# A change to a kernel

A Trainium2 kernel in raw Bass. Each change is traced through the code before it is run; then its result is given, and at the end why.

## The inputs

From the reference program:

~~~python
D_MODEL = 1024
BATCH = 1
SEQ = 256
DEPTH = 1
MEM_LEN = 256
MOBA_HEADS = 8
MOBA_HEAD_DIM = 64
MOBA_BLOCK = 256
MOBA_TOPK = 3
MOBA_Q_CHUNK = 32
RET_HEADS = 4
RET_QK_DIM = 128
RET_V_DIM = 128
RET_CHUNK = 128
ROPE_BASE = 10000.0
MEM_HEADS = 4
MEM_HEAD_DIM = 128
REL_BUCKETS = 32
REL_MAX_DIST = 2048
D_FF = 2816
CONV_WIDTH = 3
EPS = 1e-6
NEG_INF = -1e30
MOBA_W = MOBA_HEADS * MOBA_HEAD_DIM
RET_QK_W = RET_HEADS * RET_QK_DIM
RET_V_W = RET_HEADS * RET_V_DIM
MEM_W = MEM_HEADS * MEM_HEAD_DIM
IN_SIZES = (MOBA_W, MOBA_W, MOBA_W, RET_QK_W, RET_QK_W, RET_V_W, RET_V_W, MEM_W, D_MODEL, D_MODEL, D_MODEL)
IN_SPLIT_AT = tuple(int(s) for s in np.cumsum(IN_SIZES)[:-1])
D_IN = int(sum(IN_SIZES))
DEPTH_2 = 2
CHUNK = 64
RMS_EPS = 1e-6
M_HEADS = 4
M_HEAD_DIM = D_MODEL // 4
M_WIDTH = M_HEADS * M_HEAD_DIM
CONV_K = 4
P_GROUPS = 4
P_WINDOWS = (2, 4, 8, 16)
P_GROUP_DIM = D_MODEL // 4
P_WIDTH = P_GROUPS * P_GROUP_DIM
A_OUT_IN = M_WIDTH + P_WIDTH
C_HEADS = 8
def setup_inputs(seed=0):
    out = dict(first_inputs(seed))
    for name, value in second_inputs(seed + 1).items():
        if name != "x":
            out[name + "_2"] = value
    return out
def setup_inputs(seed=0):
    import zlib
    import numpy as np
    out = dict(_drawn_inputs(seed))
    spreads = {}
    factors = {'g_mix': 2.688,
     'ret_gn_gain': 5.795,
     'g_mem': 8.0,
     'g_ffn': 2.864,
     'conv_b': 2.73,
     'a_conv_b_2': 4.038,
     'a_head_norm_g_2': 7.662,
     'a_skip_2': 8.0,
     'c_norm_g_2': 8.0,
     'c_q_norm_g_2': 8.0,
     'c_kv_norm_g_2': 8.0,
     'c_qn_g_2': 8.0,
     'c_kn_g_2': 8.0}
    for name, (base, spread) in spreads.items():
        noise = np.random.default_rng([zlib.crc32(name.encode()), seed]).standard_normal(out[name].shape)
        drawn = base * np.exp(spread * noise) if base else spread * noise
        out[name] = jnp.asarray(drawn.astype(out[name].dtype))
    for name, factor in factors.items():
        out[name] = (out[name] * factor).astype(out[name].dtype)
    return out
~~~

## The kernel

This version passes the check below. Parts that the changes do not touch are left out, as marked.

~~~python
from contextlib import ExitStack
import numpy as np
import concourse.bass as bass
from concourse import mybir
F32 = mybir.dt.float32
F32R = mybir.dt.float32r
I32 = mybir.dt.int32
ALU = mybir.AluOpType
ACT = mybir.ActivationFunctionType
AX = mybir.AxisListType.X
P = 128
D = 1024
S = 256
T = S // P
KB = D // P
PIECE = 2048
RING = 3
EPS = 1e-6
SEED = float(0x5f3759df - (1 << 30) - (1 << 22))
NEG = -1e30
FF = 2816
FB = FF // P
# ... lines 23 to 28 stand in the diff
    ("wout", 4, 2, "res"), ("up", 22, 22, "dve"), ("down", 11, 2, "res"),
    ("xp", 4, 2, "dve"), ("zp", 4, 4, "dve"), ("pool", 1, 4, "dve"), ("xm", 4, 4, "dve"),
    ("om", 4, 2, "act"), ("zm", 4, 4, "dve"), ("wv", 1, 2, "act"), ("wq", 1, 4, "act"),
    ("wk", 1, 4, "act"), ("aout", 8, 2, "res"),
    ("cu", 4, 2, "act"), ("ukv", 2, 4, "act"), ("uq", 3, 3, "act"), ("cz", 4, 2, "dve"),
# ... lines 34 to 37 left out
def plan():
# ... lines 39 to 41 left out
    for name, np_, nc_, owner in PHASES:
        first[name] = (at, len(chunks))
        for c in range(nc_):
# ... lines 45 to 49 left out
            elif name in ("down", "aout", "cout"):
                end, inside = at + np_ - 1, False
            elif name in CROSSED:
# ... lines 53 to 60 left out
def p0(name):
    return FIRST[name][0]
def c0(name):
    return FIRST[name][1]
# ... lines 65 to 103 left out
LATE_SPLIT = (p0("up"), p0("xp") - 1, p0("xp"), p0("xp") + 1, p0("cu") - 1, p0("cu"), p0("cu") + 1)
PARTED = p0("cu") + 3
JOBS = [head_at(n) for n in range(MOBA0, MEM0 + MEM_H)]
def job(kind, h):
    return JOBS.index((kind, h))
SMAX = [j for j in range(len(JOBS)) if JOBS[j][0] != "ret"]
TURNED = [j for j in range(len(JOBS)) if JOBS[j][0] != "moba" or JOBS[j][1] % 2 == 0]
def program(nc, ins, out):
    ctx = ExitStack()
    with ctx:
        def sb(name, shape, dt=F32):
            return ctx.enter_context(nc.sbuf_tensor(name, shape, dt))
        def sem(name):
            return ctx.enter_context(nc.semaphore(name))
        def overlay(size, *groups):
            made = []
            for group in groups:
                with ExitStack() as own:
                    made.append([own.enter_context(nc.sbuf_tensor(*g)) for g in group])
            sb(f"overlay_{groups[0][0][0]}", [P, size // 4], F32)
            return made
# ... lines 125 to 136 stand in the diff
            [("sq", [P, 2, T, 2, 512], F32)])
        [[tok], [hthi, htlo, gbuf, ubuf, gfin],
         [ybhi, yblo, om, xmhi, xmlo, zm, xc], [_1, _2, _3, q_ml, k_ml],
         [_4, _5, _6, wsum_p, _20, zp, xpc, wsum],
         [cz, qn_c, qp_c, kn_c, v_c, kpe, cu, cqhi, cqlo], [_7, _8, _9, _10, _11, _12, ohi, olo]] = overlay(
            57344,
            [("tok", [P, 14, T, 512], F32)],
            [("hthi", [P, FB, S], F32R), ("htlo", [P, FB, S], F32R),
             ("gbuf", [P, 2, 2, S], F32), ("ubuf", [P, 2, 2, S], F32), ("gfin", [P, D], F32)],
            [("ybhi", [P, KB, S], F32R), ("yblo", [P, KB, S], F32R), ("om", [P, T, D], F32),
             ("xmhi", [P, KB, S], F32R), ("xmlo", [P, KB, S], F32R), ("zm", [P, KB, S], F32),
             ("xc", [P, KB, S], F32)],
            [("f1", [P, PIECE], F32), ("f2", [P, PIECE], F32), ("f3", [P, PIECE], F32),
             ("q_ml", [P, KB, S], F32), ("k_ml", [P, KB, S], F32)],
            [("f4", [P, PIECE], F32), ("f5", [P, PIECE], F32), ("f6", [P, PIECE], F32),
             ("wsum_p", [P, 2, 2, PAD + S], F32), ("f20", [P, PIECE - 4 * (PAD + S)], F32), ("zp", [P, KB, S], F32),
             ("xpc", [P, KB, PAD + S], F32), ("wsum", [P, 2, 2, PAD + S], F32)],
# ... lines 154 to 160 left out
        [[xn], [qk_t, prob]] = overlay(
# ... lines 162 to 164 left out
        [[bias, decay, rcos, rsin, onehot, brows], [dm, icnt, _21, mtri, mmla, invf, _13, rows, csin, ccos, ang, kpr]] = overlay(
# ... lines 166 to 168 left out
            [("dm", [P, ML_H, TRI], F32), ("icnt", [P, 4, POOL_W], F32), ("under_mtri", [P, 448], F32),
             ("mtri", [P, S], F32), ("mmla", [P, TRI], F32),
             ("invf", [P, 32], F32), ("under_rows", [P, ML_H, P], F32),
# ... lines 172 to 183 left out
        rrow = sb("rrow", [P, S])
# ... lines 185 to 191 left out
        wgate = sb("wgate", [P, KB, 8])
        wghi = sb("wghi", [P, KB, 8], F32R)
        wglo = sb("wglo", [P, KB, 8], F32R)
# ... lines 195 to 198 left out
        qss = sb("qss", [P, T, MLA_H])
        kpss = sb("kpss", [P, T])
        rqk = sb("rqk", [P, 2, T, MLA_H])
        pe_k2 = pe_t[:, :, :].rearrange("p a (b m) -> p a b m", b=2)
        def pe_k(h):
# ... lines 204 to 210 stand in the diff
        s_lo = sem("lo_ready")
        s_mm = sem("piece_multiplied")
        s_part = sem("chunk_in_piece_multiplied")
        s_emptied = {"act": sem("chunk_emptied_by_act"), "dve": sem("chunk_emptied_by_dve"),
                     "res": sem("residual_added")}
        s_res = s_emptied["res"]
# ... lines 217 to 258 left out
        s_ot, s_ohi, s_olo, s_cz, s_co, s_out = (sem(n) for n in (
            "mla_o_turned", "mla_o_hi", "mla_o_lo", "mla_z_multiplied", "mla_out_multiplied", "out_ready"))
        s_lpt, s_kz = sem("mla_pe_turned"), sem("mla_pe_zeroed")
        s_lt, s_ltq, s_ltp, s_ls, s_lse, s_lx, s_lp, s_lpe, s_lo_, s_ln = (sem(n) for n in (
            "mla_turned", "mla_qk_copied", "mla_pe_copied", "mla_scored", "mla_biased", "mla_probs",
# ... lines 264 to 269 stand in the diff
        s_md = sem("max_rows_moved")
        s_mskip = sem("ml_skip_scaled")
        s_memset = sem("memset")
        s_store = sem("out_stored")
        rows_out = nc.dram_tensor("bias_row", (MOBA_H, TRI), F32, kind="Internal").ap()
        m_rows = nc.dram_tensor("max_rows", (ML_H, S), F32, kind="Internal").ap()
# ... lines 276 to 280 left out
        def wait_chunk(eng, c):
            _, _, piece, part = CHUNKS[c]
            if part is None:
                eng.wait_ge(s_mm, piece + 1)
            else:
                eng.wait_ge(s_part, part)
        def chunk_free(eng, c):
            if c >= 0:
                eng.wait_ge(s_emptied[CHUNKS[c][0]], CHUNKS[c][1])
        FOUR = [c0(name) + n for name in ("pool", "wq", "wk") for n in (2, 3)]
        def bank(c, t=0):
            return G[2 * (c % 2) + (1 if c in FOUR else t)]
# ... lines 293 to 295 left out
        DEST = {"yr": (x1hi, x1lo, 4), "ym": (x0hi, x0lo, 4), "merged": (x0hi, x0lo, 0),
                "ffn": (x1hi, x1lo, 0), "ml": (x0hi, x0lo, 0), "mla": (x0hi, x0lo, 0),
# ... lines 298 to 328 left out
        def out_bank(t, h):
            return G[2 * ((c0("cz") + t) % 2) + h]
# ... lines 331 to 335 left out
        def rs_col(name, t):
            n = 2 * SUMS.index(name) + t
            return rstd[:, n:n + 1]
        block = ctx.enter_context(nc.Block())
        @block.sync
        def _(sp):
            def memory(n):
                sp.dma_start(memt[:, 2 * n:2 * n + 2, :].rearrange("p k s -> p (k s)"),
                             ins["memt"][:, n * 2 * S:n * 2 * S + 2 * S]).then_inc(s_memt[n], 16)
# ... lines 345 to 365 left out
            sp.dma_start(xt[:, 0:4, :].rearrange("p k s -> p (k s)"), ins["xt"][:, 0:4 * S]).then_inc(s_xt[0], 16)
            next_piece(4)
            sp.dma_start(xt[:, 4:8, :].rearrange("p k s -> p (k s)"), ins["xt"][:, 4 * S:8 * S]).then_inc(s_xt[1], 16)
# ... lines 369 to 386 left out
        def _(pe):
            mm = nc.tensor.matmul
            def passes(o, xh, xl, wh, wl, start, stop):
                mm(o, xh, wh, start=start, stop=False)
                mm(o, xh, wl, start=False, stop=False)
                return mm(o, xl, wh, start=False, stop=stop)
            def passes_t(o, xh, xl, wh, wl, start, stop):
                mm(o, wh, xh, start=start, stop=False)
                mm(o, wh, xl, start=False, stop=False)
                return mm(o, wl, xh, start=False, stop=stop)
            def piece_ready(p):
                pe.wait_ge(s_lo, p + 1)
            def tokens_piece(p, xh, xl, kbs, banks, width, first, last, mid=None):
                r = p % RING
                for t in range(T):
                    ts = slice(t * P, t * P + P)
                    for j, kb in enumerate(kbs):
                        ws = slice(j * width, (j + 1) * width)
                        i = passes(banks[t][:, 0:width], xh[:, kb, ts], xl[:, kb, ts],
                                   whi[:, r, ws], wlo[:, r, ws],
                                   first and j == 0, last and j == len(kbs) - 1)
                    if t == 0 and mid:
                        mid()
                return i
            def channels_block(r, xh, xl, kbs, off, stride, o):
                for j, kb in enumerate(kbs):
# ... lines 413 to 418 stand in the diff
                for i in which:
                    for t in ts:
                        if name in ("ffn", "mla"):
                            wait_residual(pe, TURNED_FROM[name], i // 2, t)
                        if name == "ml":
# ... lines 424 to 429 left out
                    if name == "merged":
                        chunk_free(pe, c0("br") + 4 + i // 2)
                    if name == "ckv":
                        chunk_free(pe, c0("cu"))
                    if name == "cq":
                        chunk_free(pe, c0("cu") + 1)
                    if base + i >= 1:
                        pe.wait_ge(s_tlo, base + i if name in ("yr", "ym") else base)
                    if name == "mla":
                        pe.wait_ge(s_mya, ML_H)
# ... lines 440 to 448 left out
            def row_tile(n):
                pe.wait_ge(s_diag, n)
                for t in range(T):
                    i = mm(A[0][:, t * P:t * P + P], ones[:, :], junk[:, t * P:t * P + P], start=True, stop=True)
                i.then_inc(s_rm, 1)
            def crossed_channels(p, name, i_):
                c = c0(name) + i_ % 2
                if i_ < 2:
                    chunk_free(pe, c - 2)
                r = p % RING
                for b in range(4):
                    for j in range(4):
                        kb = 4 * (i_ // 2) + j
                        ws = slice(j * 512 + b * P, j * 512 + b * P + P)
                        i = passes_t(bank(c, b // 2)[:, b % 2 * S:b % 2 * S + S], x0hi[:, kb, :], x0lo[:, kb, :],
                                     whi[:, r, ws], wlo[:, r, ws], kb == 0 and b % 2 == 0, kb == KB - 1 and b % 2 == 1)
                return i
            def crossed_piece(p, name, i_, width, mid=None):
                c = c0(name) + i_ % 2
                if i_ < 2:
                    chunk_free(pe, c - 2)
                r = p % RING
                for t in range(T):
                    ts = slice(t * P, t * P + P)
                    for j in range(4):
                        kb = 4 * (i_ // 2) + j
                        ws = slice(j * width, j * width + width)
                        i = passes(bank(c, t)[:, 0:width], x0hi[:, kb, ts], x0lo[:, kb, ts],
                                   whi[:, r, ws], wlo[:, r, ws], kb == 0, kb == KB - 1)
# ... lines 478 to 482 left out
            def k_major(p, name, i_, h, t, src, first, last):
                ts = slice(t * P, t * P + P)
                for j, (xh, xl, kb) in enumerate(src):
                    ws = slice(j * D + h * 512, j * D + h * 512 + 512)
                    i = passes(bank(c0(name) + h, t)[:, :], xh[:, kb, ts], xl[:, kb, ts],
                               whi[:, p % RING, ws], wlo[:, p % RING, ws], first and j == 0, last and j == 1)
# ... lines 489 to 498 left out
            def last_two(p, name, i_):
# ... lines 500 to 508 left out
                i.then_inc(s_mm, 1)
                turn("ml" if name == "down" else "mla", (0, 1))
                for t in range(T):
                    i = k_major(p + 1, name, i_ + 1, 1, t, b, False, True)
                    i.then_inc(*((s_kt, 1) if t == 0 else (s_mm, 1)))
            def first_two_up(p):
# ... lines 515 to 527 left out
                for n in range(2):
# ... lines 529 to 532 left out
                    i.then_inc(s_mm, 1)
            def half_block(p, n, b, kb):
                r = (p + n) % RING
                ws = slice(b * P + kb * 2 * P, b * P + kb * 2 * P + P)
# ... lines 537 to 627 left out
            def head_weigh(p):
# ... lines 629 to 645 left out
                else:
                    pe.wait_ge(s_jpe, SMAX.index(j) + 1)
# ... lines 648 to 655 left out
            def rel_rows():
# ... lines 657 to 659 left out
                mm(A[3][0:MOBA_H, 0:TRI], relb[0:33, :], onehot[0:33, :], start=True, stop=True).then_inc(s_rb, 1)
# ... lines 661 to 666 left out
            def gate_shift():
                pe.wait_ge(s_gg, 1)
                mm(A[1][0:4, S:2 * S], ident[0:8, 4:8], rows[0:8, 0, :], start=True, stop=True).then_inc(s_gt, 1)
# ... lines 670 to 694 left out
            def ml_step(p):
# ... lines 696 to 698 left out
                pe.wait_ge(s_mp, min(e, ML_H))
# ... lines 700 to 783 left out
            def z_unit(e, mid=None):
# ... lines 785 to 792 left out
                for j in range(4):
# ... lines 794 to 796 left out
                    ws = slice(j * 512, j * 512 + 512)
                    i = passes(bank(c, t)[:, :], x0hi[:, kb, ts], x0lo[:, kb, ts], whi[:, p % RING, ws],
                               wlo[:, p % RING, ws], kb == 0, kb == KB - 1)
                if t == 1:
                    i.then_inc(s_mm, 1)
            def out_unit(e, mid=None):
# ... lines 803 to 810 left out
                for h in range(2):
                    if h and mid:
                        mid()
                    for j in range(2):
                        kb = 2 * i_ + j
                        ws = slice(j * D + h * 512, j * D + h * 512 + 512)
# ... lines 817 to 820 left out
                if t == 1 and i_ < 3:
                    i.then_inc(s_mm, 1)
# ... lines 823 to 847 left out
            def first_pieces():
                for p in range(4):
                    o = [bank(p // 2, t) for t in range(T)]
                    for half in range(2):
# ... lines 852 to 856 left out
                        for t, kb, ws in order_:
                            mm(o[t][:, :], x1hi[:, kb, t * P:t * P + P], whi[:, p % RING, ws], start=kb == 0, stop=False)
                        pe.wait_ge(s_lo if half else s_lo0, p + 1)
                        for t, kb, ws in order_:
                            mm(o[t][:, :], x1hi[:, kb, t * P:t * P + P], wlo[:, p % RING, ws], start=False, stop=False)
                        pe.wait_ge(s_inlo, pair + 1)
                        for t, kb, ws in order_:
                            i = mm(o[t][:, :], x1lo[:, kb, t * P:t * P + P], whi[:, p % RING, ws], start=False,
                                   stop=kb == KB - 1)
                    i.then_inc(s_mm, 1)
            keep_awake()
            first_pieces()
            for p in range(4, Z0):
# ... lines 870 to 895 left out
                if p in (p0("up") + 1, p0("down") + 10, p0("aout") + 7):
                    continue
# ... lines 898 to 905 left out
                elif name in CROSSED:
# ... lines 907 to 909 left out
                elif (name, i_) == ("up", 0):
                    first_two_up(p)
                    continue
                elif (name, i_) in (("down", 9), ("aout", 6)):
                    last_two(p, name, i_)
                    continue
                elif name in ("memkv", "qkv", "z", "om"):
                    xh, xl = (x1hi, x1lo) if name == "memkv" else (x0hi, x0lo)
                    c = c0(name) + i_ // 2
                    if i_ % 2 == 0:
                        chunk_free(pe, c - 2)
                    i = tokens_piece(p, xh, xl, range(4 * (i_ % 2), 4 * (i_ % 2) + 4),
                                     (bank(c, 0), bank(c, 1)), 512, i_ % 2 == 0, i_ % 2 == 1)
                elif name == "br":
# ... lines 924 to 926 left out
                            pe.wait_ge(s_yalo, 4)
                        else:
                            pe.wait_ge(s_tlo, sum(fills(("yr", "ym")[i_ // 2 - 1])[:2]))
                    chunk_free(pe, c - 2)
                    xh, xl = (x0hi, x0lo) if i_ >= 4 else (x1hi, x1lo)
# ... lines 932 to 937 stand in the diff
                    chunk_free(pe, c - (4 if name == "xm" and i_ < 2 else 2))
                    for b in range(2):
                        i = channels_block(r, xh, xl, range(KB), b * P, 2 * P,
                                           bank(c)[:, b * S:b * S + S])
                elif name in ("down", "aout"):
                    c = c0(name)
                    src = k_source(name, i_)
                    for h in range(2):
                        if i_ == 0:
                            chunk_free(pe, c - 2 + h)
                        for t in range(T):
                            i = k_major(p, name, i_, h, t, src, i_ == 0, False)
                elif name in ("pool", "wq", "wk"):
                    for g in range(4):
                        c = c0(name) + g
                        chunk_free(pe, c - (2 if g < 2 and name != "wk" else 4))
                        if name == "pool":
                            pe.wait_ge(s_mixlo, g + 1)
                            xh, xl = x1hi, x1lo
                        else:
                            pe.wait_ge(s_xclo, 4)
                            xh, xl = x1hi, x1lo
                        for d in range(2):
                            i = channels_block(r, xh, xl, (2 * g, 2 * g + 1), g * 512 + d * P, S,
                                               bank(c)[:, d * S:d * S + S])
# ... lines 963 to 968 left out
                elif name == "wv":
                    pe.wait_ge(s_xmlo, 4)
                    for pair in range(2):
                        c = c0(name) + pair
                        chunk_free(pe, c - 2)
                        for t in range(T):
                            for h in (2 * pair, 2 * pair + 1):
                                for j in range(2):
                                    ws = slice(h * 512 + j * S, h * 512 + j * S + S)
                                    o = bank(c, t)[:, (h % 2) * S:(h % 2) * S + S]
                                    ts = slice(t * P, t * P + P)
                                    i = passes(o, xmhi[:, 2 * h + j, ts], xmlo[:, 2 * h + j, ts],
                                               whi[:, r, ws], wlo[:, r, ws], j == 0, j == 1)
                        if pair == 0:
                            i.then_inc(s_part, 1)
                elif name == "uq":
                    c = c0(name) + i_
                    chunk_free(pe, c - 2)
                    for t in range(T):
                        ts = slice(t * P, t * P + P)
                        for j in range(3):
                            ws = slice(j * 512, j * 512 + 512)
                            i = passes(bank(c, t)[:, :], cqhi[:, 2 + j, ts], cqlo[:, 2 + j, ts],
                                       whi[:, r, ws], wlo[:, r, ws], j == 0, j == 2)
                elif name == "ukv":
                    for n in range(2):
                        c = c0(name) + 2 * i_ + n
                        chunk_free(pe, c - 2)
                        for t in range(T):
                            ts = slice(t * P, t * P + P)
                            for j in range(2):
                                ws = slice(j * D + n * 512, j * D + n * 512 + 512)
                                i = passes(bank(c, t)[:, :], cqhi[:, j, ts], cqlo[:, j, ts],
                                           whi[:, r, ws], wlo[:, r, ws], j == 0, j == 1)
                        if n == 0:
                            i.then_inc(s_part, 1)
                i.then_inc(s_mm, 1)
            mla_tail()
        @block.scalar
        def _(act):
# ... lines 1009 to 1013 left out
            def split(p):
# ... lines 1015 to 1017 left out
                if p >= RING:
                    act.wait_ge(s_mm, p - RING + 1)
                nc.scalar.copy(whi[:, p % RING, :], raw[:, p % RING, :]).then_inc(s_hi, 1)
# ... lines 1021 to 1040 left out
            def square(name, h, t):
# ... lines 1042 to 1047 left out
                dst = xn[:, t, c] if name in ("ffn", "mla") else sq[:, int(name == "ml"), t, h, :]
# ... lines 1049 to 1051 left out
            def row_copy(n):
                act.wait_ge(s_rm, n)
                nc.scalar.copy(rrow[:, :], A[0][:, 0:S]).then_inc(s_rrow, 1)
# ... lines 1055 to 1113 left out
            def split_half(p, h):
                r = p % RING
                act.wait_ge(s_piece[r] if h or p >= 2 else s_half_piece[p], 16 * (p // RING + 1))
                if p >= RING:
                    act.wait_ge(s_mm, p - RING + 1)
                nc.scalar.copy(whi[:, r, h * D:h * D + D], raw[:, r, h * D:h * D + D])\
                    .then_inc(s_hi if h else s_hi0, 1)
            def turn_hi(name, which):
                base, _, kbs = fills(name)
                hi, _, d0 = DEST[name]
                act.wait_ge(s_mm, FREE[name])
                for i in which:
                    if i == 2 and name in FREE_2:
                        act.wait_ge(s_mm, FREE_2[name])
# ... lines 1128 to 1138 left out
            def rel_copy():
                act.wait_ge(s_rb, 1)
                nc.scalar.copy(brows[0:MOBA_H, :], A[3][0:MOBA_H, 0:TRI]).then_inc(s_rbs, 1)
# ... lines 1142 to 1146 left out
            def head_act(p):
                if head_at(p - 2) and head_at(p - 2)[0] != "ret":
# ... lines 1149 to 1152 left out
                    nc.scalar.copy(prob_t[:, n % 2, 0:w], A[2][:, 0:w]).then_inc(s_jpe, 1)
                if head_at(p - 3) and head_at(p - 3)[0] == "moba" and head_at(p - 3)[1] % 2:
                    h = head_at(p - 3)[1]
                    act.wait_ge(s_yo, h // 2 + 1)
                    act.wait_ge(s_mm, p0("qkv"))
                    nc.scalar.copy(x1hi[:, h // 2, :], A[3][:, 0:S]).then_inc(s_yahi, 1)
# ... lines 1159 to 1176 left out
            def ml_act(p):
# ... lines 1178 to 1188 left out
                for h in {3: (0,), 4: (1,), 5: (2, 3)}.get(e, ()):
                    act.wait_ge(s_mya, h + 1)
                    act.wait_ge(s_mm, p0("aout"))
# ... lines 1192 to 1200 left out
            def xc_act(p):
# ... lines 1202 to 1210 left out
                if 0 <= i < 4:
                    act.wait_ge(s_silu, i + 1)
                    if i == 0:
                        act.wait_ge(s_mm, p0("xm"))
# ... lines 1215 to 1258 left out
            def z_tanh(n):
                act.wait_ge(s_csqr, 4)
                act.wait_ge(s_mm, Z0 + 2 * n + 2)
# ... lines 1262 to 1265 left out
            def mla_o_hi(h):
                act.wait_ge(s_ot, h + 1)
                if h == 0:
                    act.wait_ge(s_mm, Z0)
                nc.scalar.activation(ohi[:, h, :], A[0][:, 0:S], ACT.Copy, scale=0.5).then_inc(s_ohi, 1)
            def mla_pe_copies(k):
                act.wait_ge(s_lpt, k + 1)
                src = A[2 if k == 1 else 3]
                nc.scalar.copy(pe_q[:, k, 0:S], src[:, 0:S])
                nc.scalar.copy(pe_k(2 * k)[0:64, :], src[0:64, S:2 * S])
                nc.scalar.copy(pe_k(2 * k + 1)[64:128, :], src[64:128, S:2 * S]).then_inc(s_ltp, 1)
            def mla_tail():
# ... lines 1278 to 1281 left out
                for e in range(14):
# ... lines 1283 to 1286 left out
                    if 2 <= e < MLA_H + 2:
                        act.wait_ge(s_lp, e - 1)
                        nc.scalar.copy(prob_t[:, e % 2, 0:TRI], A[2][:, 0:TRI]).then_inc(s_lpe, 1)
# ... lines 1290 to 1304 left out
            def empty(p, late):
                for c, (owner, number, end, part) in enumerate(CHUNKS):
                    if end != p:
                        continue
                    name = [n for n, *_ in PHASES if c0(n) <= c][-1]
                    if late != (name in ("up", "xm", "zp", "zm")):
                        continue
# ... lines 1312 to 1316 left out
                    if name in ("up", "xm", "zp", "zm"):
                        chunk_free(act, c)
                    if name in ("memkv", "qkv", "z"):
                        slot = {"memkv": (8, 9), "qkv": range(8), "z": (10, 11, 12, 13, 1, 2)}[name][n]
                        if (name, n) == ("qkv", GR):
                            for t in range(T):
                                i = nc.scalar.activation(tok[:, 11, t, :], bank(c, t)[:, :], ACT.Tanh,
                                                         scale=hrstd[:, HALF["mix"], t:t + 1])
                            i.then_inc(s_tanh, 1)
                            continue
                        if n == 0 and name != "z":
                            act.wait_ge(s_rs, RS[{"memkv": "mem", "qkv": "mix"}[name]])
                        if name == "z" and n == 1:
                            chunk_free(act, c0("qkv") + GR)
# ... lines 1331 to 1334 left out
                        for t in range(T):
                            if name == "z":
                                done = nc.scalar.activation(tok[:, slot, t, :], bank(c, t)[:, :], ACT.Tanh,
                                                            scale=hrstd[:, HALF["mix"], t:t + 1])
                            else:
                                done = nc.scalar.activation(tok[:, slot, t, :], bank(c, t)[:, :], ACT.Copy,
                                                            scale=rs_col("mem" if name == "memkv" else "mix", t))
                    elif name == "up":
                        kind, i = n % 2, n // 2
# ... lines 1344 to 1349 stand in the diff
                                                     bias=pcol("conv_b", blk), scale=pcol("conv_w", 88 + blk))
                        o.then_inc(s_cv, 1)
                    elif name == "xm":
                        for b in range(2):
                            blk = 2 * n + b
                            nc.scalar.activation(xc[:, blk, :], prob[:, n % 2, b * S:b * S + S], ACT.Identity,
                                                 bias=pcol("a_conv_b", blk), scale=pcol("a_conv_w", 24 + blk))
                        nc.scalar.copy(xmhi[:, 2 * n:2 * n + 2, :].rearrange("p k s -> p (k s)"),
                                       prob[:, n % 2, :]).then_inc(s_cv, 1)
                    elif name in ("zp", "zm"):
                        dst, z = prob_t, (zp if name == "zp" else zm)
                        if n >= 2:
                            act.wait_ge(s_zd, (0 if name == "zp" else 4) + n - 1)
                        nc.scalar.activation(dst[:, n % 2, :],
                                             z[:, 2 * n:2 * n + 2, :].rearrange("p k s -> p (k s)"),
                                             ACT.Tanh, scale=0.5).then_inc(s_tanh, 1)
                    elif name == "om":
# ... lines 1367 to 1369 left out
                        for t in range(T):
                            done = nc.scalar.activation(om[:, t, n * 512:n * 512 + 512], bank(c, t)[:, :],
                                                        ACT.Tanh, scale=hrstd[:, HALF["ml"], t:t + 1])
                    elif name == "wv":
                        for t in range(T):
                            done = nc.scalar.copy(v_ml[:, t, 2 * n:2 * n + 2, 0:S],
                                                  bank(c, t)[:, :].rearrange("p (h d) -> p h d", d=S))
                    elif name in ("wq", "wk"):
                        dst = (q_ml if name == "wq" else k_ml)[:, 2 * n:2 * n + 2, :]
                        if name == "wq" and n == 0:
                            act.wait_ge(s_mm, p0("wv") + 1)
                        done = nc.scalar.activation(dst.rearrange("p k s -> p (k s)"), bank(c)[:, :],
                                                    ACT.Copy, scale=1.0 if name == "wq" else 1.0 / 16)
                    elif name == "cu":
# ... lines 1384 to 1386 left out
                        for t in range(T):
                            done = nc.scalar.activation(cu[:, t, a:a + CUW[n]], bank(c, t)[:, 0:CUW[n]],
                                                        ACT.Copy, scale=rs_col("mla", t))
                    elif name == "uq":
                        if n == 0:
                            act.wait_ge(s_rs, RS["cq"])
                        dst = (qp_c[:, :, :, :], qn_c[:, :, 0:4, :], qn_c[:, :, 4:8, :])[n]
                        for t in range(T):
                            done = nc.scalar.activation(dst[:, t].rearrange("p h d -> p (h d)"), bank(c, t)[:, :],
                                                        ACT.Copy, scale=rs_col("cq", t))
                    elif name == "ukv":
                        if n == 0:
                            act.wait_ge(s_rs, RS["ckv"])
                        dst = (kn_c, kn_c, v_c, v_c)[n][:, :, 4 * (n % 2):4 * (n % 2) + 4, :]
                        for t in range(T):
                            done = nc.scalar.activation(dst[:, t].rearrange("p h d -> p (h d)"), bank(c, t)[:, :],
                                                        ACT.Copy, scale=rs_col("ckv", t))
                    if owner == "act":
                        done.then_inc(s_emptied["act"], 1)
# ... lines 1406 to 1412 left out
            split_half(1, 0)
            input_hi("mem", (3,))
            split_half(1, 1)
            act.dma_start(relb[0:32, :], ins["rel_bias"]).then_inc(s_rel, 16)
            act.dma_start(onehot[:, :], ins["onehot"]).then_inc(s_onehot, 16)
# ... lines 1418 to 1423 stand in the diff
                elif p not in LATE_SPLIT and p > 0:
                    split(p + 2)
                empty(p - 1, True)
                if p == 2:
                    act.dma_start(xres[:, :, :].rearrange("p t d -> p (t d)"), ins["x"]).then_inc(s_x, 16)
# ... lines 1429 to 1442 left out
                if p == 20:
                    act.wait_ge(s_gat, 16)
                    nc.scalar.copy(wghi[:, :, :], wgate[:, :, :]).then_inc(s_gh, 1)
# ... lines 1446 to 1453 left out
                if p == p0("up"):
                    act.dma_start(gfin[:, :], ins["gfin"]).then_inc(s_gfin, 16)
                    for dst, src in ((icnt[:, :, :].rearrange("p g s -> p (g s)"), "icnt"),
                                     (mtri[:, :], "mtri"), (mmla[:, :], "mmla"), (invf[:, :], "invf")):
                        act.dma_start(dst, ins[src]).then_inc(s_c2, 16)
                gates_act(p)
                i = p - p0("up")
                if 3 < i < 25 and i % 2 == 0:
                    act.wait_ge(s_h, (i - 2) // 2)
                    k = i - 4
                    nc.scalar.copy(hthi[:, k:k + 2, :], ubuf[:, (k // 2) % 2, :, :]).then_inc(s_hhi, 1)
# ... lines 1465 to 1470 left out
                if p0("zp") <= p < p0("pool"):
                    b = p - p0("zp")
                    act.wait_ge(s_mixm, b + 1)
                    nc.scalar.copy(x1hi[:, 2 * b:2 * b + 2, :], xpc[:, 2 * b:2 * b + 2, PAD:PAD + S]).then_inc(s_mixhi, 1)
                if p == p0("pool") + 1:
                    for g in range(4):
                        chunk_free(act, c0("pool") + g)
                        nc.scalar.copy(ybhi[:, 2 * g:2 * g + 2, :].rearrange("p k s -> p (k s)"),
# ... lines 1479 to 1488 left out
        def _(dve):
# ... lines 1490 to 1500 left out
            def split(p):
# ... lines 1502 to 1504 left out
                V.tensor_tensor(wlo[:, p % RING, :], raw[:, p % RING, :],
                                whi[:, p % RING, :].bitcast(F32), ALU.subtract).then_inc(s_lo, 1)
# ... lines 1507 to 1534 left out
            def summed(name):
                dve.wait_ge(s_ss, SUMS.index(name) + 1)
# ... lines 1537 to 1561 left out
            def residual(name, h, t):
# ... lines 1563 to 1568 left out
                V.tensor_tensor(x, bank(c, t)[:, :], x, ALU.add).then_inc(s_res, 1)
# ... lines 1570 to 1639 left out
            def tanh_gate(name, n):
                dve.wait_ge(s_tanh, (1 if name == "zp" else 5) + n + 1)
                dst, th = (zp if name == "zp" else zm), prob_t
# ... lines 1643 to 1665 left out
            def pool_dve(p):
# ... lines 1667 to 1670 left out
                if p0("zp") <= p < p0("pool"):
                    b = p - p0("zp")
                    dve.wait_ge(s_mixhi, b + 1)
                    V.tensor_tensor(x1lo[:, 2 * b:2 * b + 2, :], xpc[:, 2 * b:2 * b + 2, PAD:PAD + S],
                                    x1hi[:, 2 * b:2 * b + 2, :].bitcast(F32), ALU.subtract).then_inc(s_mixlo, 1)
# ... lines 1676 to 1797 left out
            def gates_dve(p):
                q = p - p0("xp")
                if q == 4:
                    dve.wait_ge(s_gm, 1)
                    dve.wait_ge(s_rrow, 2)
                    V.tensor_tensor(rows[0:8, 0, :], A[1][0:8, 0:S], rrow[0:8, :], ALU.mult).then_inc(s_gg, 1)
# ... lines 1804 to 1903 left out
            def mla_pe_k():
                sq = junk[:, 0:P].rearrange("p (t d) -> p t d", t=T)
# ... lines 1906 to 1978 left out
            def z_gate(n):
# ... lines 1980 to 1983 left out
                i.then_inc(s_emptied["dve"], 1)
            def mla_tail():
# ... lines 1986 to 1988 left out
                for e in range(14):
                    if e in (3, 7):
                        dve.wait_ge(s_emptied["dve"], CHUNKS[c0("cz") + (e - 3) // 4][1])
# ... lines 1992 to 2021 left out
            def empty(p):
                for c, (owner, number, end, part) in enumerate(CHUNKS):
                    if end != p or owner != "dve":
                        continue
# ... lines 2026 to 2028 left out
                    if name == "qkv":
                        dve.wait_ge(s_tanh, 1)
                        for t in range(T):
                            i = V.scalar_tensor_tensor(tok[:, 6, t, :], tok[:, 11, t, :], 1.0, bank(c, t)[:, :],
                                                       ALU.add, ALU.mult)
                    elif name == "br":
                        br, half_ = divmod(n, 2)
                        zs = ((10, 11), (12, 13), (1, 2))[br][half_]
                        chunk_free(dve, c0("z") + 2 * br + half_)
                        for t in range(T):
                            i = V.scalar_tensor_tensor(tok[:, zs, t, :], tok[:, zs, t, :], 1.0, bank(c, t)[:, :],
# ... lines 2040 to 2044 left out
                    elif name == "xp":
# ... lines 2046 to 2049 left out
                        for t in range(T):
                            k = 4 * n + 2 * t
                            i = V.tensor_tensor(xpc[:, k:k + 2, PAD:PAD + S],
                                                bank(c, t)[:, :].rearrange("p (b s) -> p b s", b=2),
                                                rrow[:, :].unsqueeze(1).broadcast_to([P, 2, S]), ALU.mult)
                    elif name in ("up", "xm", "zp", "zm"):
                        if n == 0 and name == "up":
                            dve.wait_ge(s_rrow, 1)
                        if n >= 2 and name in ("up", "xm"):
                            dve.wait_ge(s_tap if name == "up" else s_tapx, n - 1)
                        dst = {"up": lambda: u_up[:, n % 2, :, :],
# ... lines 2061 to 2066 stand in the diff
                        dve.wait_ge(s_zd, n + 1)
                        for b in range(2):
                            blk = 2 * n + b
                            i = V.scalar_tensor_tensor(ybt[:, n, b * S:b * S + S], bank(c)[:, b * S:b * S + S],
                                                       hc(4 + blk), zp[:, blk, :], ALU.mult, ALU.mult)
                    i.then_inc(s_emptied["dve"], 1)
# ... lines 2073 to 2082 left out
            for p in range(Z0):
# ... lines 2084 to 2089 left out
                if p >= ML0 + ML_H:
# ... lines 2091 to 2095 left out
                elif p == 1:
                    split_half(3, 0)
                    split_half(3, 1)
                elif p not in LATE_SPLIT and p > 0 and p != p0("pool"):
                    split(p + 2)
                head_divide(p)
                if p < ML0 + ML_H:
# ... lines 2103 to 2146 left out
        def _(pool):
# ... lines 2148 to 2160 left out
            pool.dma_start(scratch.rearrange("h (p n) -> h p n", p=P),
                           rows_out.unsqueeze(1).broadcast_to([MOBA_H, P, TRI])).then_inc(s_rbd, 16)
# ... lines 2163 to 2213 left out
            pool.dma_start(m_rows, rows[0:ML_H, 2, :]).then_inc(s_md, 16)
            pool.wait_ge(s_md, 16)
            pool.dma_start(dm[:, :, 0:S], m_rows.unsqueeze(0).broadcast_to([P, ML_H, S])).then_inc(s_md, 16)
# ... lines 2217 to 2222 left out
            Q.tensor_tensor(dm[:, :, S:TRI], dm[:, :, S:TRI],
                            mtri[:, 0:P].unsqueeze(1).broadcast_to([P, ML_H, P]), ALU.add).then_inc(s_mw, 1)
            pool.wait_ge(s_mm, p0("zm") + 4)
            Q.memset(v_ml[:, :, :, S:S + 1], 1.0).then_inc(s_vones, 1)
# ... lines 2227 to 2244 left out
            for k in range(2):
# ... lines 2246 to 2251 left out
                Q.tensor_tensor(qpe[:, :, hs_, 32:64], tmp[:, 2], tmp[:, 3], ALU.add).then_inc(s_cpe, 1)
# ... lines 2253 to 2376 left out
~~~

## The check

Each version is built for the chip and then run in the instruction-level simulator with its race detector on. The run must end, and the outputs must be finite and agree with the reference within bounds. A version can fail by a data race, a semaphore race, a deadlock, NaN or inf, wrong values, a read of memory that it has not written, or a refusal by the build. The simulator fills memory that was never written with NaN and refuses most reads of bytes that still belong to an earlier tile.

## Change 1, to the kernel above

~~~diff
--- before.py
+++ after.py
@@ -23,6 +23,7 @@
 MOBA_H, RET_H, MEM_H, ML_H, MLA_H = 8, 4, 4, 4, 8
 TRI = 384
 POOL_W = 16
+SIDES = list(range(2, 22, 2))
 PAD = POOL_W // 2
 PHASES = [
     ("memkv", 4, 2, "act"), ("qkv", 16, 8, "mix"), ("z", 12, 6, "act"), ("br", 6, 6, "dve"),
@@ -125,12 +126,12 @@
         raw = sb("raw", [P, RING, PIECE])
         whi = sb("whi", [P, RING, PIECE], F32R)
         wlo = sb("wlo", [P, RING, PIECE], F32R)
-        [[x0hi, x0lo], [_x0, xt], [u_up], [v_ml]] = overlay(
+        [[x0hi, x0lo], [_x0, xt], [u_up, u_lo], [v_ml]] = overlay(
             16384, [("x0hi", [P, KB, S], F32R), ("x0lo", [P, KB, S], F32R)],
             [("under_xt", [P, PIECE], F32), ("xt", [P, KB, S], F32)],
-            [("u_up", [P, 2, 2, S], F32)], [("v_ml", [P, T, ML_H, S + 1], F32)])
-        [[x1hi, x1lo], [_x2, pe_t, qpe], [pe_q], [_x1, memt], [sq]] = overlay(
-            16384, [("x1hi", [P, KB, S], F32R), ("x1lo", [P, KB, S], F32R)],
+            [("u_up", [P, 2, 2, S], F32), ("u_lo", [P, 2, S], F32)], [("v_ml", [P, T, ML_H, S + 1], F32)])
+        [[x1hi, x1lo], [x1], [_x2, pe_t, qpe], [pe_q], [_x1, memt], [sq]] = overlay(
+            16384, [("x1hi", [P, KB, S], F32R), ("x1lo", [P, KB, S], F32R)], [("x1", [P, 2, KB, S], F32R)],
             [("under_pe_t", [P, PIECE], F32), ("pe_t", [P, 2, 4 * P], F32), ("qpe", [P, T, MLA_H, 64], F32)],
             [("pe_q", [P, 4, 4 * P], F32)],
             [("under_memt", [P, PIECE], F32), ("memt", [P, KB, S], F32)],
@@ -204,7 +205,8 @@
             return pe_q[:, h, S:2 * S] if h < 4 else pe_k2[:, h // 2 - 2, h % 2, :]
         hm = [qk_t[:, i, :].rearrange("p (t d) -> p t d", t=T) for i in range(2)]
         ybt = om[:, :, :].rearrange("p t (n s) -> p (t n) s", s=512)
-        G = [ctx.enter_context(nc.psum_tensor(f"gemm{i}", [P, 512], F32)) for i in range(4)]
+        PAIRS = [ctx.enter_context(nc.psum_tensor(f"gemm{i}", [P, 2, 512], F32)) for i in range(2)]
+        G = [PAIRS[i // 2][:, i % 2, :] for i in range(4)]
         A = [ctx.enter_context(nc.psum_tensor(f"head{i}", [P, 512], F32)) for i in range(4)]
         s_piece = [sem(f"piece_loaded{i}") for i in range(RING)]
         s_hi = sem("hi_ready")
@@ -264,6 +266,7 @@
             "mla_probs_turned", "mla_probs_copied", "mla_weighed", "mla_done"))
         s_gat = sem("gate_weights_loaded")
         s_rc = sem("rotary_loaded")
+        s_side, s_scaled = sem("up_side_copied"), sem("up_scaled")
         s_zero, s_wsum = sem("zeros_ready"), sem("window_sums_ready")
         s_hm = sem("ml_h_gated")
         s_vones = sem("value_ones_ready")
@@ -413,6 +416,12 @@
                     ws = slice(off + j * stride, off + j * stride + P)
                     i = passes_t(o, xh[:, kb, :], xl[:, kb, :], whi[:, r, ws], wlo[:, r, ws],
                                  j == 0, j == len(kbs) - 1)
+                return i
+            def both_sides(o, r, b):
+                for kb in range(KB):
+                    ws = slice(b * P + kb * 2 * P, b * P + kb * 2 * P + P)
+                    mm(o.rearrange("p (a s) -> p a s", a=2), whi[:, r, ws], x1[:, :, kb, :], start=kb == 0, stop=False)
+                    i = mm(o[:, 0:S], wlo[:, r, ws], x1[:, 0, kb, :], start=False, stop=kb == KB - 1)
                 return i
             def turn(name, which, ts=(0, 1)):
                 base, n, kbs = fills(name)
@@ -932,6 +941,11 @@
                     kb0 = 0 if i_ // 2 == 0 else 4
                     i = tokens_piece(p, xh, xl, range(kb0, kb0 + 4), (bank(c, 0), bank(c, 1)), 512,
                                      True, True, (lambda: turn("merged", (0, 1))) if i_ == 5 else None)
+                elif name == "up" and i_ in SIDES:
+                    c = c0(name) + i_
+                    chunk_free(pe, c - 2)
+                    for b in range(2):
+                        i = both_sides(bank(c, b), r, b)
                 elif name in ("up", "zp", "xm", "zm"):
                     xh, xl = (x1hi, x1lo) if name == "up" else (x0hi, x0lo)
                     c = c0(name) + i_
@@ -1344,6 +1358,8 @@
                         buf = (gbuf, ubuf)[kind][:, i % 2, :, :]
                         if i >= 2:
                             act.wait_ge(s_hlo, i - 1)
+                        if n in SIDES:
+                            act.wait_ge(s_scaled, SIDES.index(n) + 1)
                         for b in range(2):
                             blk = kind * FB + 2 * i + b
                             o = nc.scalar.activation(buf[:, b, :], u_up[:, n % 2, b, :], ACT.Identity,
@@ -1418,6 +1434,9 @@
             split_half(2, 0)
             split_half(2, 1)
             for p in range(Z0):
+                if p - 1 - p0("up") in SIDES:
+                    act.wait_ge(s_mm, p)
+                    nc.scalar.copy(u_lo[:, :, :], PAIRS[(c0("up") + p - 1 - p0("up")) % 2][:, :, S:2 * S])                        .then_inc(s_side, 1)
                 if p == 1:
                     split_half(3, 0)
                     split_half(3, 1)
@@ -2061,6 +2080,14 @@
                                "xm": lambda: prob[:, n % 2, :].rearrange("p (b s) -> p b s", b=2),
                                "zp": lambda: zp[:, 2 * n:2 * n + 2, :],
                                "zm": lambda: zm[:, 2 * n:2 * n + 2, :]}[name]()
+                        if name == "up" and n in SIDES:
+                            dve.wait_ge(s_side, SIDES.index(n) + 1)
+                            V.tensor_tensor(dst, PAIRS[c % 2][:, :, 0:S], u_lo[:, :, :],
+                                            ALU.add).then_inc(s_emptied["dve"], 1)
+                            chunk_free(dve, c)
+                            V.tensor_tensor(dst, dst, rrow[:, :].unsqueeze(1).broadcast_to([P, 2, S]),
+                                            ALU.mult).then_inc(s_scaled, 1)
+                            continue
                         i = V.tensor_tensor(dst, bank(c)[:, :].rearrange("p (b s) -> p b s", b=2),
                                             rrow[:, :].unsqueeze(1).broadcast_to([P, 2, S]), ALU.mult)
                     elif name == "pool":
~~~

### Trace

1. Hunks in order.
- `SIDES` = 2, 4, ..., 20: ten indices of the "up" phase.
- Overlays: `u_lo` [P,2,S] is placed after `u_up`, in the `x0hi`/`x0lo` region. `x1` [P,2,KB,S] F32R is a new view in the `x1hi`/`x1lo` region.
- PSUM: `PAIRS`, two tensors [P,2,512], replace four; `G` becomes views of them.
- Semaphores `s_side` and `s_scaled`.
- PE: `both_sides`, and a new `elif` for SIDES pieces that writes `bank(c, 0)` and `bank(c, 1)`.
- ACT: a wait on `s_scaled` in `empty`; at the loop head, a copy of columns S:2S of a pair into `u_lo`, with `s_side`.
- DVE: an add and then an in-place multiply for SIDES chunks, with `continue`.

2. Overlay bytes. `x1hi` is 8*256*4 = 8192 bytes at offset 0, and `x1lo` the next 8192. `x1` is 2*8*256*4 = 16384, so `x1[:, 0]` is `x1hi` and `x1[:, 1]` is `x1lo`. The size equals the reserved 16384. The left-hand list names six groups and six are passed, so the unpacking matches. `u_up` takes 2*2*256*4 = 4096 bytes and `u_lo` 2048, ending at 6144 of 16384. `under_xt` and `xt` are another group of the same region.

3. Does `u_lo` overwrite something live? Bytes 4096 to 6144 are `x0hi[:, 4:6, :]`. `DEST` puts "merged" there, read by the wout pieces. The first ACT write follows `act.wait_ge(s_mm, p)` with p = p0("up")+3, so every wout matmul has completed. The next user is "ml"; ACT writes the hi half there. ACT has by then passed `act.wait_ge(s_scaled, SIDES.index(n) + 1)` with value 10, and DVE's last `u_lo` read (the add for n=20) precedes that multiply behind `chunk_free(dve, c)`. Both ends are ordered.

4. PSUM views. [P,2,512] F32 is 4096 bytes per partition, exactly two banks; `G[i]` is one 2 KiB bank. Two pairs and four `A` tensors make eight banks, as before. Slicing a slice again is already done with `pe_k2[:, h // 2 - 2, h % 2, :]`. `o.rearrange("p (a s) -> p a s", a=2)` acts on a [P,512] view and gives [P,2,256].

5. `both_sides` by hand, n=2, b=0, kb=0: stationary `whi[:, r, 0:128]`, moving `x1[:, :, 0, :]` of [P,2,256], 512 columns with a step of 2048 elements between sides. The Trainium skill's TensorE page allows 512 moving columns for all dtypes, and the output is one full bank. `start` is set, so the bank's bits clear and all 512 columns are overwritten. Then `wlo` times the hi side goes to columns 0:S with `start=False`: bits there are set, so it adds. At kb=7 the weights start at 1792 (b=0) or 1920 (b=1), ending inside 2048, the same slices as `channels_block` with off b*P and stride 2*P. Columns 0:S hold whi*hi + wlo*hi; S:2S hold whi*lo. The three products match `passes_t`.

6. Does the missing `stop` on columns S:2S matter? The last matmul that covers them has `stop=False`. The PSUM page states that `last_mm` behaves as flag 0x0, without observable effect. In `crossed_channels`, columns of b=0 likewise never receive a `stop`. Values do not depend on it.

7. Bank reuse. All SIDES chunks have one parity, so they share one pair. For n=2, `chunk_free(pe, c - 2)` waits for DVE's emptying of chunk 0. That covers the first bank; who last used the second? The wout chunk of that parity did, through `residual`. Up reads "ffn", whose turning passes `wait_residual` on both t, on the same PE queue. For n=4 the wait is the add of n=2, which itself waited on `s_side`, so ACT's read of both banks is over too. After n=20, down's `chunk_free(pe, c - 2 + h)` with h=0 names up 20. Odd chunks stay in the other pair.

8. ACT against DVE on a bank: the PSUM page counts even two concurrent reads as a collision. DVE issues `dve.wait_ge(s_side, SIDES.index(n) + 1)` before the add, so ACT's read has completed. PE meanwhile writes the other pair, other banks. No collision follows.

9. Counts. `s_side`: one per SIDES chunk, wait 1 at n=2, 5 at n=10, 10 at n=20. `s_emptied["dve"]`: the add increments once and `continue` skips the common increment, so the numbering in `CHUNKS` holds. `chunk_free(dve, c)` then makes the multiply wait for the add, which the skill's VectorE page requires for a same-engine read after write. `s_scaled` rises 1 to 10.

10. `u_lo` is single buffered. ACT writes n=4 at iteration up+5; at iteration up+3, `empty(p - 1, True)` for n=2 waited for `s_scaled` 1, after the add. Ordered.

11. Early release: the add now signals "emptied" while `u_up` is unscaled. Which readers rely on it? ACT's convolution also waits on `s_scaled`. The tap code is left out. Taps add onto the buffer that ACT writes, and `s_cv` is raised after ACT's wait, so a tap held by `s_cv` sees scaled data; its own wait is unseen. DVE's `s_tap` wait before overwriting `u_up` still precedes the branch.

12. Operands: the add has one PSUM input, [P,2,256], and `u_lo` from SBUF; the multiply is SBUF only. Bank b pairs with `u_lo[:, b, :]` and `u_up[:, n % 2, b, :]`. (a + u_lo)*rrow equals the former result. ACT reads PSUM fp32 and writes SBUF fp32. All legal.

13. Deadlock? At iteration p ACT waits for `s_mm` p, then does `split(p + 2)`, which waits for the same p-3+2+1 = p. PE's piece p-1 needs its lo weights, made at p-3. The new edge is DVE's empty of piece q waiting for ACT's head of iteration q+1, hence for all ACT work of iteration q. In iteration q = up+4 that includes `act.wait_ge(s_h, 1)`, concerning chunks 0 and 1. Those chunks were emptied by DVE before and convolved by ACT at iterations up+1 and up+2, so the product can be ready early; for q = up+10 it is pair 3, chunks 6 and 7, again two to three iterations old. The line that raises `s_h` is left out, so this cycle cannot be excluded from the print, though the lag makes it unlikely.

14. Forecast: a pass is expected. The riskiest access is ACT's read of the pair's side columns into the single `u_lo`; it is closed by `dve.wait_ge(s_side, ...)` before the add and `act.wait_ge(s_scaled, ...)` before the next write. The remaining risks are a deadlock through the unseen `s_h` placement, then a race in the unseen tap waits.

Verdict before the run: it passes the check (chance of passing: 76 in 100).

### Result

The version read memory that it had not written, or went out of bounds.

~~~text
RuntimeError: Attempt to read data for sbuf tensor x1 (id: 19) accessed memory that's potentially conflicting with
  - x1hi (line 123, 
~~~

## Trying a fix

The message refuses a read through `x1` (id 19) because its bytes belong to `x1hi`; line 123 goes with `x1hi`, the `made.append` allocation in `overlay`. The message is cut after that. `turn` fills "ffn" through `x1hi` and `x1lo`; then `both_sides` reads `x1[:, :, kb, :]`, a third allocation that nothing writes. Step 2's arithmetic holds (8192 + 8192 = 16384), but equal addresses do not make one tensor. The added group `[("x1", [P, 2, KB, S], F32R)]` set this off. A repair needs writer and reader to share one tensor. Copying into `x1` would need more space, so `x1` becomes the allocation and `x1hi`, `x1lo` its slices, as `G` is of `PAIRS`. `u_lo` is written and read under its own name, so it needs no mending.

~~~diff
--- before.py
+++ after.py
@@ -131,10 +131,11 @@
             [("under_xt", [P, PIECE], F32), ("xt", [P, KB, S], F32)],
             [("u_up", [P, 2, 2, S], F32), ("u_lo", [P, 2, S], F32)], [("v_ml", [P, T, ML_H, S + 1], F32)])
-        [[x1hi, x1lo], [x1], [_x2, pe_t, qpe], [pe_q], [_x1, memt], [sq]] = overlay(
-            16384, [("x1hi", [P, KB, S], F32R), ("x1lo", [P, KB, S], F32R)], [("x1", [P, 2, KB, S], F32R)],
+        [[x1], [_x2, pe_t, qpe], [pe_q], [_x1, memt], [sq]] = overlay(
+            16384, [("x1", [P, 2, KB, S], F32R)],
             [("under_pe_t", [P, PIECE], F32), ("pe_t", [P, 2, 4 * P], F32), ("qpe", [P, T, MLA_H, 64], F32)],
             [("pe_q", [P, 4, 4 * P], F32)],
             [("under_memt", [P, PIECE], F32), ("memt", [P, KB, S], F32)],
             [("sq", [P, 2, T, 2, 512], F32)])
+        x1hi, x1lo = x1[:, 0, :, :], x1[:, 1, :, :]
         [[tok], [hthi, htlo, gbuf, ubuf, gfin],
          [ybhi, yblo, om, xmhi, xmlo, zm, xc], [_1, _2, _3, q_ml, k_ml],
~~~

Every write through `x1hi` or `x1lo` now lands in `x1`, so `both_sides` reads bytes of the tensor that holds them. Addresses, the 16384-byte total and all semaphore counts stay. The printed uses only slice the two names, which views allow. Left-out lines could use a handle differently, and the unseen placement of `s_h` or the tap waits could show a second fault that the refused read hid. A pass is the likelier outcome. Chance of passing: 80 in 100.

The patched version passed the check.

The run confirms that `x1` as the one allocation behind `x1hi`, `x1lo` and the joint operand satisfies the ownership check; the patched version was not run on a chip. Addresses, instructions and waits stay, so the patch only quiets the check, gives up nothing of the change, and leaves no printed place to mend. The cause's "`turn` fills "ffn" through `x1hi` and `x1lo`" is false: PE's `turn` writes PSUM, and ACT's `turn_hi` takes the hi destination from `DEST`.

## Why change 1 failed

The deciding rule is in the check: most reads are refused while their bytes still belong to another tensor, whatever the addresses say. Before the change the printed up branch read `x1hi` and `x1lo`, the names that `DEST` gives for "ffn".

The SBUF page says that an operand is a start address with steps and counts, so a chip sees no tensor name and would read the same data: only the checker objects.

The trace in hindsight. Step 2 went wrong. It computed correctly that "`x1[:, 0]` is `x1hi` and `x1[:, 1]` is `x1lo`", then took equal addresses as enough. Step 1 had already called `x1` "a new view", though it is a separate allocation, and step 2 never asked who writes those bytes under that name. Step 5 used `x1[:, :, kb, :]` as a moving operand and checked only shape, step and columns, so it passed the same spot again. Step 14 therefore ranked `u_lo` as the riskiest access, though that tensor is written and read under its own name.

The deadlock and tap race that steps 11, 13 and 14 left open are not faults shown by any run: the patched version keeps those lines and passed the check. The byte totals of steps 2 and 4 and the semaphore counts of step 9 recount correctly.

To carry over. When a change adds a second tensor over the bytes of existing ones to read them as one operand, check that the last write of those bytes before the read goes under the new name. Under this checker matching addresses are not enough; one allocation with slices as views satisfies it.
